# A change to a kernel

A Trainium2 kernel in Tile. Each change is traced through the code before it is run; then its result is given, and at the end why.

## The inputs

From the reference program:

~~~python
D_MODEL = 1024
BATCH = 1
SEQ = 1024
DEPTH = 1
DEC_BATCH = 8
DEC_SEQ = 1
PAST_LEN = 8192
PAGE_SIZE = 128
D_MIX = D_MODEL
D_GDN = D_MIX // 2
D_SGU = D_MIX - D_GDN
GDN_HEADS = 4
GDN_DK = D_GDN // GDN_HEADS
GDN_DV = D_GDN // GDN_HEADS
GDN_CHUNK = 64
CONV_W = 4
D_QKV = 3 * D_GDN
SGU_HEADS = 4
SGU_DH = D_SGU // SGU_HEADS
SGU_CHUNK = 128
D_FF = 4 * D_MODEL
D_PLE = 256
D_IN = D_QKV + D_GDN + 2 * GDN_HEADS + 2 * D_SGU
EPS = 1e-6
kernel_name = 'hybrid_gdn_chunkmlp_decode_step'
_first_inputs = setup_inputs
_narrow_inputs = setup_inputs
~~~

The reference program's inputs, by name, type and shape:

~~~text
x_prompt: float32 [1, 1024, 1024]
x_sample: float32 [8, 1, 1024]
state_conv: float32 [1, 8, 3, 1536]
state_gdn: float32 [1, 8, 4, 128, 128]
p_prompt: float32 [1, 1, 1024, 256]
p_sample: float32 [1, 8, 1, 256]
g_mix: float32 [1, 1024]
w_in: float32 [1, 1024, 3080]
w_conv: float32 [1, 4, 1536]
a_log: float32 [1, 4]
dt_bias: float32 [1, 4]
gdn_norm: float32 [1, 128]
sgu_ln_g: float32 [1, 512]
sgu_ln_b: float32 [1, 512]
w_s: float32 [1, 4, 128, 128]
b_s: float32 [1, 4, 128]
w_out: float32 [1, 1024, 1024]
g_ff: float32 [1, 1024]
w_up: float32 [1, 1024, 4096]
w_down: float32 [1, 4096, 1024]
g_ple: float32 [1, 1024]
w_ple: float32 [1, 256, 1024]
w_ple_gate: float32 [1, 1024, 1024]
g_final: float32 [1024]
~~~

## The kernel

This version passes the check below. Parts that the changes do not touch are left out, as marked.

~~~python
from contextlib import ExitStack
import concourse.bass as bass
import concourse.tile as tile
from concourse import mybir
from concourse._compat import with_exitstack
from concourse.masks import make_identity
F32 = mybir.dt.float32
F32R = mybir.dt.float32r
I32 = mybir.dt.int32
AF = mybir.ActivationFunctionType
ALU = mybir.AluOpType
AX = mybir.AxisListType
# ... lines 13 to 18 stand in the diff
D = 1024
KD = D // P
NH = 4
NU = T // P
DIN = 3080
DFF = 4096
DPLE = 256
EPS = 1e-6
PRI = 1000
# ... lines 28 to 37 stand in the diff
    tc: tile.TileContext,
    x_prompt,
    x_sample,
# ... lines 41 to 69 left out
):
    nc = tc.nc
    V, S, G, PE, SY = nc.vector, nc.scalar, nc.gpsimd, nc.tensor, nc.sync
    def pool(name, bufs=1, space=None):
        kw = {} if space is None else {"space": space}
        if space is not DRAM:
            kw["reuse_waits"] = "tile"
        return tc.tile_pool(name=name, bufs=bufs, **kw)
# ... lines 78 to 81 left out
    sr = ctx.enter_context(pool("sr"))
    sl = ctx.enter_context(pool("sl"))
    dram = ctx.enter_context(pool("dram", 1, DRAM))
    ident = cst.tile([P, P], F32, name="ident")
    make_identity(nc, ident)
    ones = cst.tile([P, P], F32, name="ones")
    G.memset(ones, 1.0)
    RA = [act.tile([P, NT], F32R, name=f"ra{i}") for i in range(16)]
# ... lines 90 to 98 left out
        S.activation(dst[0], src, AF.Copy, scale=gain)
        V.scalar_tensor_tensor(dst[1], in0=src, scalar=gain, in1=f32(dst[0]), op0=ALU.mult, op1=ALU.subtract)
    def load_w(src, hi_eng=S, lo_eng=V, prio=PRI):
        a, b = src.shape[1], src.shape[2]
        st = wst.tile([P, 1024], F32, tag="st", name="st")
        hi = wsp.tile([P, 1024], F32R, tag="whi", name="whi")
        lo = wsp.tile([P, 1024], F32R, tag="wlo", name="wlo")
        with tc.high_priority(prio):
            SY.dma_start(st.rearrange("p (a b) -> p a b", a=a), src)
            split(hi[:, :], lo[:, :], st[:, :], hi_eng, lo_eng)
        return hi.rearrange("p (a b) -> p a b", a=a), lo.rearrange("p (a b) -> p a b", a=a)
    gps = [None]
    def gemm_steps(whi, wlo, xs, evac, blocks=range(NB)):
        nk = len(whi)
        for n in blocks:
            o, w = BLK[n]
            ps = gps[0].tile([P, BW], F32, tag="g", name="g")
            for k in range(nk):
                xh, xl = xs[k][0][:, o : o + w], xs[k][1][:, o : o + w]
# ... lines 118 to 128 stand in the diff
    clock = [0.0]
    tasks = []
    def spawn(gen, delay=0.0):
        tasks.append([clock[0] + delay, gen])
    def wake():
        for t in list(tasks):
            while t in tasks and t[0] <= clock[0]:
# ... lines 136 to 147 left out
    def rsqrt(pl, out, a, tag):
        sh = list(a.shape)
        i = pl.tile(sh, I32, tag=tag + "i", name=tag + "i")
        t = pl.tile(sh, F32, tag=tag + "t", name=tag + "t")
        V.tensor_single_scalar(i, a.bitcast(I32), 1, ALU.logical_shift_right)
        V.tensor_scalar(i, i, -1, 0x5F3759DF, op0=ALU.mult, op1=ALU.add)
        r = i.bitcast(F32)
        for n in range(3):
            V.scalar_tensor_tensor(t, in0=r, scalar=-0.5, in1=a, op0=ALU.mult, op1=ALU.mult)
            V.tensor_mul(t, t, r)
            V.scalar_tensor_tensor(out if n == 2 else r, in0=t, scalar=1.5, in1=r, op0=ALU.add, op1=ALU.mult)
    xfm_d = dram.tile([KD, P, NT], F32, name="xfm_d")
    row_d = dram.tile([16, 1152], F32, name="row_d")
    gc_d = dram.tile([NH, T], F32, name="gc_d")
    rb_d = dram.tile([NH, T], F32, name="rb_d")
    inv_d = dram.tile([2, NH, 4, NU, 32, 32], F32, name="inv_d")
    ck_d = dram.tile([NH, NU, P, 5, P], F32, name="ck_d")
    us_d = dram.tile([32, P], F32, name="us_d")
    or_d = dram.tile([NH, P, T], F32, name="or_d")
    vs_d = dram.tile([NH, P, NT], F32, name="vs_d")
# ... lines 168 to 180 stand in the diff
            tg, nb = (("kt", 1), ("vt", 1), ("dt", 1), ("va", 1), ("at", 2), ("at", 2), ("sf", 2), ("sf", 2), ("kp", 1))[c]
            t = sr.tile([P, NT], F32, tag=tg, bufs=nb, name="xt")[:, :D]
            r = P if c < NU else TS
            SY.dma_start(t[:r], x_prompt[0, c * P : (c + 1) * P, :] if c < NU else x_sample[:, 0, :])
            xt.append((t, r, c))
# ... lines 186 to 191 left out
        units = [j * 512 + h * P for h in range(NH) for j in range(3)]
# ... lines 193 to 202 left out
        ps = prx.tile([P, 81], F32, tag="rB", bufs=1, name="vT")
# ... lines 204 to 208 left out
        triu = mc.tile([P, P], F32, name="triu")
        G.affine_select(triu, ones, pattern=[[1, P]], compare_op=ALU.is_ge, fill=0.0, base=0, channel_multiplier=-1)
        mneg = mc.tile([P, P], F32, name="mneg")
        V.tensor_scalar(mneg, triu, -1.0, 1e30, op0=ALU.add, op1=ALU.mult)
        nega = mc.tile([P, NH], F32, name="nega")
        SY.dma_start(nega, a_log[0].partition_broadcast(P))
        dtb = mc.tile([P, NH], F32, name="dtb")
# ... lines 216 to 221 stand in the diff
        for n, (o, w) in enumerate(BLK):
            c0, c1 = o // P, (o + w + P - 1) // P
            while len(xt) < min(c1 + 3, NU + 1):
                load_x(len(xt))
            for t, r, c in xt[c0:c1]:
                junk = pro.tile([P, D], F32, tag="junk", bufs=1, name="junk")
                S.activation(junk[:r], t[:r], AF.Square, accum_out=ssx[:r, c : c + 1])
            prio = tc.high_priority(2 * PRI)
            prio.__enter__()
            sc_ = slice(c0, c1)
# ... lines 232 to 241 left out
            for k in range(KD):
# ... lines 243 to 249 left out
                if k % 4 != 3:
                    S.copy(xf[:, :w], ps[:, :w])
                else:
                    V.tensor_copy(xf[:, :w], ps[:, :w])
                S.copy(RA[2 * k][:, o : o + w], xn[:, :w])
                (V if k % 4 == 1 else G).tensor_sub(RA[2 * k + 1][:, o : o + w], xn[:, :w], f32(RA[2 * k][:, o : o + w]))
                SY.dma_start(xfm_d[k, :, o : o + w], xf[:, :w])
        xs = [(RA[2 * k], RA[2 * k + 1]) for k in range(KD)]
        prx_cm.__exit__(None, None, None)
        pro_cm.__exit__(None, None, None)
# ... lines 260 to 265 stand in the diff
        gg = mc.tile([P, NH, 16], F32, name="gg")
        gc = mc.tile([P, 64], F32, name="gc")
        ngc = mc.tile([P, 32], F32, name="ngc")
        eg = mc.tile([P, 64], F32, name="eg")
        el = mc.tile([P, 32], F32, name="el")
# ... lines 271 to 276 stand in the diff
            S.copy(bgs.rearrange("p a b -> p (a b)"), zero)
            G.tensor_copy(bgs[:, :, 0:8], bgw)
            G.tensor_sub(bgs[:, :, 8:16], bgw, f32(bgs[:, :, 0:8]))
            bgt = sr.tile([16, NT], F32, tag="dt", name="bgt")
            for n, (o, w) in enumerate(BLK):
                ps = gps[0].tile([P, BW], F32, tag="g", name="g")
# ... lines 283 to 290 left out
        def gates(bgt):
# ... lines 292 to 322 left out
            PE.matmul(ps[:, 32:], lhsT=ones, rhs=gflat, start=True, stop=True)
            V.tensor_copy(gc, ps)
            V.tensor_scalar_mul(ngc, ps[:, :32], -1.0)
            S.activation(eg, gc, AF.Exp)
# ... lines 327 to 329 left out
            yield 0.6
            ps = pst("gcT", (32, P))
            PE.transpose(ps, gc[:, :32], ident)
# ... lines 333 to 338 stand in the diff
        tail = mc.tile([P, 12, 12], F32, name="tail")
        ainv = mc.tile([P, 1024], F32, name="ainv")
        xinv = mc.tile([P, 1024], F32, name="xinv")
        def gemm_units(*evacs):
            ws = []
            for _ in evacs:
                ws.append(wq[ui[0]])
# ... lines 346 to 353 left out
        def conv_in(j, h):
            pre = sl.tile([P, NT + 4], F32, tag="pre", bufs=2, name="pre")
            V.memset(pre[:, 0:3], 0.0)
            def evac(ps, n, o, w):
                S.copy(pre[:, 3 + o : 3 + o + w], ps[:, :w])
            return pre, evac
        def conv(j, h, pre, dst):
            m = j * NH + h
            S.activation(dst, pre[:, 0:T], AF.Copy, scale=cw[:, 0, m : m + 1])
            for t in range(1, 4):
# ... lines 364 to 370 stand in the diff
            conv(j, h, pre, dst)
        def transposes(src, u0, name, **kw):
            ps = pst(name, **kw)
            for a in range(4):
                PE.transpose(ps[:, a * P : (a + 1) * P], src[:, (u0 + a) * P : (u0 + a + 1) * P], ident)
# ... lines 376 to 433 stand in the diff
            with tc.high_priority(PRI):
                V.tensor_mul(at, at, dt)
            yield KK
            for u in range(0, NU, 2):
                ps = pst("kk")
                for a in range(2):
                    c = slice((u + a) * P, (u + a + 1) * P)
                    PE.matmul(ps[:, a * 256 : a * 256 + 256], lhsT=k[:, c], rhs=kq[:, :, c], start=True, stop=True)
                for a in range(2):
                    c = slice((u + a) * P, (u + a + 1) * P)
                    r = rk[:, u + a : u + a + 1]
                    V.scalar_tensor_tensor(at[:, c], in0=ps[:, a * 256 : a * 256 + P], scalar=r, in1=at[:, c],
                                           op0=ALU.mult, op1=ALU.mult)
# ... lines 447 to 454 stand in the diff
            for b in range(4):
                SY.dma_start(inv_d[0, h, b].rearrange("u s c -> s u c"),
                             at3[32 * b : 32 * b + 32, :, 32 * b : 32 * b + 32])
            SY.dma_start(ainv[hp, :], inv_d[0, h].rearrange("b u s c -> (b u) (s c)"))
            A = ainv[hp, :].rearrange("p (s c) -> p s c", c=32)
            X = xinv[hp, :].rearrange("p (i j) -> p i j", j=32)
            G.memset(xinv[hp, :], 0.0)
            G.memset(xinv[hp, :][:, 0:1024:33], 1.0)
            for j in range(31):
                m = 31 - j
                w = j + 1
                t = tn.tile([P, 256], F32, tag="it", bufs=2, name="it")
                tv = t[hp, : m * w].rearrange("p (i c) -> p i c", c=w)
                a = A[:, j, j + 1 :][:, :, None].to_broadcast([32, m, w])
                x = X[:, j : j + 1, :w].to_broadcast([32, m, w])
# ... lines 470 to 476 stand in the diff
            G.memset(sf, 0.0)
            G.memset(t64[0:64], 0.0)
            Q = [slice(32 * b, 32 * b + 32) for b in range(4)]
            td = [t64[Q[0], :, 0:32], t64[Q[1], :, 32:64], t64[Q[2], :, 0:32], t64[Q[3], :, 0:32]]
            for b in range(4):
                SY.dma_start(td[b], inv_d[1, h, b].rearrange("u i j -> i u j"))
            for b in range(4):
                V.transpose(sf3[Q[b], :, Q[b]], td[b])
# ... lines 485 to 579 stand in the diff
            V.tensor_mul(f, rq, rq)
            V.tensor_mul(oss, oss, f)
            V.tensor_scalar(oss, oss, 1.0 / P, EPS, op0=ALU.mult, op1=ALU.add)
            rsqrt(sm, f[:, :], oss[:, :], "ro")
            V.tensor_mul(f, f, rq)
            g["f"] = f
        def gdn_out(h):
            hi, lo = RA[8 + 2 * h], RA[9 + 2 * h]
            f = gs[h]["f"]
            for u0 in (0, 4, 8):
                w = 512 if u0 < 8 else TS
                cs = slice(u0 * P, u0 * P + w)
                z = tn.tile([P, 512], F32, tag="zt", bufs=2, name="zt")
                SY.dma_start(z[:, :w], zs_d[h, :, cs])
                if u0 < 8:
                    o = tn.tile([P, 512], F32, tag="sq", bufs=2, name="oh")
                    SY.dma_start(o, or_d[h, :, cs])
                    V.tensor_mul(v3(o), v3(o), f[:, u0 : u0 + 4, None].to_broadcast([P, 4, P]))
                    yield 4.0
                    ps = transposes(o, 0, "oT")
                else:
                    ps = og[:, h * TS : h * TS + TS]
                V.scalar_tensor_tensor(z[:, :w], in0=ps, scalar=gdnn, in1=z[:, :w], op0=ALU.mult, op1=ALU.mult)
# ... lines 603 to 618 stand in the diff
                conv(0, h, qp[0], kq[:, 1, :T])
                conv(1, h, kp[0], kq[:, 0, :T])
# ... lines 621 to 629 stand in the diff
                S.activation(t[:, o : o + w], ps[:, :w], func)
            yield from gemm_units(evac)
            SY.dma_start(dst, t)
# ... lines 633 to 643 stand in the diff
                    PE.transpose(ps[:11, b * P : b * P + P], tail[:, a * 4 + b, 0:11], ident)
                tr = sr.tile([11, 512], F32, tag="va", name="tr")
                V.tensor_copy(tr, ps[:11, :])
                SY.dma_start(conv_prompt[0, 0, :, a * 512 : a * 512 + 512], tr[0:3, :])
# ... lines 648 to 653 stand in the diff
                SY.dma_start(hist, state_conv[0, :, :, a * 512 : a * 512 + 512].rearrange("t j f -> (t j) f"))
                yield 3.0
                ps = pst("hT", (P, 96))
                for b in range(4):
                    m = a * 4 + b
                    PE.transpose(ps[:, b * 24 : b * 24 + 24], hist[:, b * P : (b + 1) * P], ident[:24, :24])
                V.tensor_copy(xx[:, a * 4 : a * 4 + 4, :, 0:3], ps.rearrange("p (m t j) -> p m t j", m=4, j=3))
            V.tensor_copy(xx[:, :, :, 3], tail[:, :, 3:11])
            sa = mc.tile([P, 3, NH, TS], F32, name="sa")
            sb = mc.tile([P, 3, NH, TS], F32, name="sb")
            saf = sa.rearrange("p j h t -> p (j h) t")
            sbf = sb.rearrange("p j h t -> p (j h) t")
            for j in range(4):
                wj = cw[:, j, :, None].to_broadcast([P, 12, TS])
                dst = saf if j == 0 else sbf
# ... lines 669 to 681 left out
            dq = mc.tile([P, 32], F32, name="dq")
            rsf = rs.rearrange("p a b -> p (a b)")
            V.tensor_scalar_add(rsf, ps[:, :64], 1e-6)
            rsqrt(mc, rsf, rsf, "rs")
# ... lines 686 to 688 left out
            V.tensor_mul(dq, dq, rs[:, 1, :])
            V.tensor_mul(kq_s[:, :, 0], sk_, rs[:, 1, :])
            V.tensor_mul(kq_s[:, :, 1], sq_, rs[:, 0, :])
# ... lines 692 to 698 stand in the diff
                    PE.matmul(ps[:, 2 * r : 2 * r + 2], lhsT=s0[:, t, :], rhs=kq_s[:, r, :], start=True, stop=True)
            btf = mc.tile([P, 32], F32, name="btf")
            V.tensor_copy(btf.rearrange("p (h t) -> p h t", h=NH), beta[:, :, NU:])
            so = mc.tile([P, 32, 2], F32, name="so")
            V.tensor_mul(so, ps.rearrange("p (r j) -> p r j", j=2), egf[:, :, None].to_broadcast([P, 32, 2]))
            su = mc.tile([P, 32], F32, name="su")
# ... lines 705 to 710 left out
            ps = pst("so", (P, 32))
            PE.matmul(ps, lhsT=ones, rhs=pr[:, 0, :], start=True, stop=True)
            V.tensor_scalar(rs[:, 0, :], ps, 1.0 / P, EPS, op0=ALU.mult, op1=ALU.add)
            rsqrt(mc, rs[:, 1, :], rs[:, 0, :], "rt")
            V.tensor_mul(og, og, rs[:, 1, :])
            yield 1.0
            ps = pst("uT", (32, P))
            PE.transpose(ps, su, ident)
            sur = mc.tile([32, P], F32, name="sur")
            V.tensor_copy(sur, ps)
# ... lines 721 to 743 stand in the diff
                vc = tn.tile([P, NH, P], F32, tag="sq", bufs=2, name="vc")
                SY.dma_start(vc[:, :, :r], vs_d[:, :, c * P : c * P + r].rearrange("j p c -> p j c"))
                yield 2.5
                for j in range(NH):
                    PE.transpose(ps[:r, j * P : j * P + P], vc[:, j, :r], ident)
                if c == NU:
                    vt = mc.tile([TS, 512], F32, name="vg8")
                else:
                    if c % 2 == 0:
                        vt2 = sr.tile([P, 2, 512], F32, tag=("kt", "vt", "dt", "va")[c // 2], name="vg")
                    vt = vt2[:, c % 2, :]
                st6 = sm.tile([P, 6], F32, tag="st6", name="st6")
                mv = sm.tile([P, 2], F32, tag="mv", name="mv")
                V.bn_stats(st6[:r], ps[:r])
                V.bn_aggr(mv[:r], st6[:r])
                rv = sm.tile([P, 1], F32, tag="rv", name="rv")
                V.tensor_scalar_add(mv[:r, 1:2], mv[:r, 1:2], EPS)
                rsqrt(sm, rv[:r], mv[:r, 1:2], "rl")
                V.tensor_scalar(vt[:r], ps[:r], mv[:r, 0:1], rv[:r], op0=ALU.subtract, op1=ALU.mult)
# ... lines 763 to 768 stand in the diff
                hs = slice(h * P, h * P + P)
                for c0 in (0, 4):
                    ps = pst("mx")
                    for a in range(4):
                        PE.matmul(ps[:, a * P : a * P + P], lhsT=vgs[c0 + a][:, hs], rhs=wsT[:, h, :], start=True, stop=True)
                    mt = tn.tile([P, 512], F32, tag="zt", bufs=2, name="mt")
                    V.tensor_add(v3(mt[:, :]), v3(ps[:, :]), bsb[:, h : h + 1, :].to_broadcast([P, 4, P]))
                    cs = slice(c0 * P, c0 * P + 512)
                    G.tensor_mul(us[h][:, cs], us[h][:, cs], mt)
                    yield 1.0
                ps = pst("ms", (P, TS))
                PE.matmul(ps, lhsT=vgs[NU][:TS, hs], rhs=i8[:, h, :], start=True, stop=True)
                V.scalar_tensor_tensor(us[h][:, T:NT], in0=ps, scalar=bsb[:, h, 0:1], in1=us[h][:, T:NT],
                                       op0=ALU.add, op1=ALU.mult)
        us = []
# ... lines 784 to 806 stand in the diff
                sv3 = load_s0(r4 // TS)
                G.tensor_mul(sv3, sv3, egf[:, r4 : r4 + 8, None].to_broadcast([P, 8, P]))
# ... lines 809 to 814 stand in the diff
            for _ in range(2):
                xk = sl.tile([P, 2, NT], F32, tag="kq", bufs=2, name="x1")
                X1 += [xk[:, 0, :], xk[:, 1, :]]
            X1 += [sl.tile([P, NT], F32, tag="fo", bufs=2, name="x1") for _ in range(2)]
            for m in range(KD):
                SY.dma_start(X1[m], xfm_d[m])
            RB = [sr.tile([P, NT], F32R, tag=t, bufs=b, name="rb")
                  for t, b in (("at", 2), ("at", 2), ("sf", 2), ("sf", 2), ("dt", 1), ("kp", 1), ("kt", 1), ("vt", 1))]
            XN = [(RA[2 * m], RA[2 * m + 1]) if m < 4 else (RB[2 * m - 8], RB[2 * m - 7]) for m in range(KD)]
            def out_half(half):
                xs = [(RA[8 * half + 2 * k], RA[8 * half + 2 * k + 1]) for k in range(4)]
                r0 = 512 * (1 - half)
                for m2 in range(4):
# ... lines 828 to 830 left out
                    for m in (2 * m2, 2 * m2 + 1):
                        c = slice((m % 2) * P, (m % 2) * P + P)
                        def evo(ps, n, o, w):
                            b = slice(o, o + w)
# ... lines 835 to 837 left out
                        yield from gemm_steps([whi[:, k, c] for k in range(4)], [wlo[:, k, c] for k in range(4)], xs, evo)
            def out_src(half, m):
                r0 = 512 * (1 - half)
# ... lines 841 to 850 stand in the diff
    wst2 = ctx.enter_context(pool("wst2"))
    gps[0] = ctx.enter_context(pool("psg2", 4, PSUM))
    pss = ctx.enter_context(pool("pss2", 4, PSUM))
# ... lines 854 to 866 left out
    def stage():
        n = len(staged)
        if n < len(plan):
            st = (wst if n % 2 else wst2).tile([P, 1024], F32, tag="st", name="st")
# ... lines 871 to 873 left out
    def halves():
        n = len(ready)
        if n < len(plan):
            hi = wsp.tile([P, 1024], F32R, tag="whi", name="whi")
            lo = wsp.tile([P, 1024], F32R, tag="wlo", name="wlo")
# ... lines 879 to 890 left out
    def unit(xs, evac, blocks=range(NB)):
# ... lines 892 to 901 left out
    def tok_stat(ss, power, chunks=range(NU + 1)):
        ps = pss.tile([P, 16], F32, tag="s2", name="ms")
# ... lines 904 to 914 left out
        else:
            rsqrt(tp, tok[:, :], tok[:, :], "rp")
        return tok
    def row_stat(ss, out, i, power):
        tok = tok_stat(ss, power)
        ps = pss.tile([P, P], F32, tag="s2", name="msT")
        PE.transpose(ps[:9, :], tok, ident)
        row = tp.tile([9, P], F32, tag="row", bufs=1, name="row")
# ... lines 923 to 934 stand in the diff
        for j in range(4):
            hi, lo = RA[8 + 2 * j], RA[9 + 2 * j]
            def evu(ps, n, o, w):
# ... lines 938 to 940 left out
                S.activation(hi[:, o : o + w], t[:, :w], AF.Square)
                V.tensor_mul(q[:, :w], t[:, :w], t[:, :w])
                V.tensor_sub(lo[:, o : o + w], q[:, :w], f32(hi[:, o : o + w]))
            unit(xs, evu)
            hs.append((hi, lo))
        for m2 in range(4):
            whi, wlo = next_w()
            for m in (2 * m2, 2 * m2 + 1):
                c = slice((m % 2) * P, (m % 2) * P + P)
                def evd(ps, n, o, w):
# ... lines 951 to 953 left out
                    (V if b == 7 else G).tensor_add(xv, xv, t[:, :w])
                    if b == 7:
# ... lines 956 to 961 stand in the diff
        SY.dma_start(st, w_ple[0, k * P : (k + 1) * P, :])
        split(wpl[k][0][:, :], wpl[k][1][:, :], st[:, :], S, V)
    pp = [(RA[8 + 2 * k], RA[9 + 2 * k]) for k in range(2)]
    for n, (o, w) in enumerate(BLK):
        pt = []
        for c in range(o // P, (o + w + P - 1) // P):
            t = tp.tile([P, DPLE], F32, tag="pt", bufs=4, name="pt")
            r = P if c < NU else TS
# ... lines 970 to 972 left out
            ps = pss.tile([P, 512], F32, tag="s2", name="pT")
# ... lines 974 to 981 left out
        ps = pss.tile([P, BW], F32, tag="s2", name="em")
# ... lines 983 to 995 left out
                ps = pss.tile([P, 512], F32, tag="s2", name="yT")
# ... lines 997 to 1003 left out
    for blocks in ((0, 1), (2,)):
        for m in range(KD):
            def evg(ps, n, o, w):
# ... lines 1007 to 1010 left out
                xv = X1[m][:, o : o + w]
                G.tensor_add(xv, xv, t[:, :w])
# ... lines 1013 to 1018 stand in the diff
    "dt_bias", "gdn_norm", "sgu_ln_g", "sgu_ln_b", "w_s", "b_s", "w_out", "g_ff", "w_up", "w_down", "g_ple", "w_ple",
    "w_ple_gate", "g_final",
]
_OUTS = [
    (1, T, D), (TS, 1, D), (1, 1, 3, 1536), (1, 1, NH, P, P), (1, TS, 3, 1536), (1, TS, NH, P, P), (1, TS, 1, 512),
]
def kernel(**inputs):
    import numpy as _np
    import concourse.bacc as _bacc
    import concourse.tile as _tile
    from concourse.bass_utils import run_bass_kernel_spmd as _run
    nc = _bacc.Bacc("TRN2", target_bir_lowering=False, num_devices=1)
    arrays, args = {}, []
    for name in _INS:
        a = _np.ascontiguousarray(inputs[name])
        arrays[f"in_{name}"] = a
# ... lines 1035 to 1041 stand in the diff
~~~

## The check

Each version is built for the chip and then run in the instruction-level simulator with its race detector on. The run must end, and the outputs must be finite and agree with the reference within bounds. A version can fail by a data race, a semaphore race, a deadlock, NaN or inf, wrong values, a read of memory that it has not written, or a refusal by the build. The simulator fills memory that was never written with NaN and refuses most reads of bytes that still belong to an earlier tile. Tile gives a tile its slot at its first write; tiles of one tag take their slots in the order in which the code first writes them, while other ready work may be reordered; a deadlock over slots is found when the kernel is built.

## Change 1, to the kernel above

~~~diff
--- before.py
+++ after.py
@@ -13,6 +13,7 @@
 PSUM = bass.MemoryType.PSUM
 DRAM = bass.MemoryType.DRAM
 P = 128
+mark = lambda *a: None
 T = 1024
 TS = 8
 NT = T + TS
@@ -28,10 +29,13 @@
 BLK = [(0, 384), (384, 384), (768, 264)]
 BW = 384
 NB = len(BLK)
-HOP = 1.1
-CONV = 12.0
+HOP = 0.9
+CONV = 9.0
 KK = 15.0
-RB_W = 5.0
+PP = 3
+MRG = 1.8
+INV = 49.0
+RB_W = 8.0
 @with_exitstack
 def trunk_step_kernel(
     ctx: ExitStack,
@@ -118,11 +122,10 @@
                 PE.matmul(ps[:, :w], lhsT=whi[k], rhs=xh, start=(k == 0), stop=False)
                 PE.matmul(ps[:, :w], lhsT=wlo[k], rhs=xh, start=False, stop=False)
                 PE.matmul(ps[:, :w], lhsT=whi[k], rhs=xl, start=False, stop=(k == nk - 1))
-                if k % 2 == 1:
-                    if k == nk - 1:
-                        with tc.high_priority(PRI):
-                            evac(ps, n, o, w)
-                    yield 6 * w * 0.000425
+                if k == nk - 1:
+                    with tc.high_priority(PRI):
+                        evac(ps, n, o, w)
+                yield 3 * w * 0.000425
     def gemm(whi, wlo, xs, evac, blocks=range(NB)):
         for _ in gemm_steps(whi, wlo, xs, evac, blocks):
             pass
@@ -168,13 +171,13 @@
     zs_d = dram.tile([NH, P, NT], F32, name="zs_d")
     with ExitStack() as mix:
         mc = mix.enter_context(pool("mc"))
-        gps[0] = mix.enter_context(pool("psg", 2, PSUM))
+        gps[0] = mix.enter_context(pool("psg", 6 - PP, PSUM))
         sm = mix.enter_context(pool("sm", 2))
-        def pst(name, shape=(P, 512), tag="pp", bufs=2):
+        def pst(name, shape=(P, 512), tag="pp", bufs=PP):
             return pss.tile(list(shape), F32, tag=tag, bufs=bufs, name=name)
         pro_cm = pool("pro")
         pro = pro_cm.__enter__()
-        prx_cm = pool("prx", 5, PSUM)
+        prx_cm = pool("prx", PP + 1, PSUM)
         prx = prx_cm.__enter__()
         xt = []
         def load_x(c):
@@ -216,6 +219,7 @@
         SY.dma_start(dtb, dt_bias[0].partition_broadcast(P))
         S.activation(nega, nega, AF.Exp)
         V.tensor_scalar_mul(nega, nega, -1.0)
+        mark(nc, 'x')
         ssx = pro.tile([P, 9], F32, name="ssx")
         V.memset(ssx, 1.0)
         rstd = pro.tile([P, 9], F32, name="rstd")
@@ -260,6 +264,7 @@
         tn = mix.enter_context(pool("tn", 3))
         pss = mix.enter_context(pool("pss", 1, PSUM))
         psc = mix.enter_context(pool("psc", 1, PSUM))
+        mark(nc, 'units')
         ui = [0]
         bgw = mc.tile([P, KD, 8], F32, name="bgw")
         beta = mc.tile([P, NH, 16], F32, name="beta")
@@ -271,6 +276,7 @@
         egs = mc.tile([P, NH, TS], F32, name="egs")
         SY.dma_start(bgw, w_in[0, :, 2048:2056].rearrange("(k p) m -> p k m", p=P), allow_slow_non_contiguous=True)
         def gate_inputs():
+            mark(nc, 'bg')
             bgs = sr.tile([P, KD, P], F32R, tag="kt", name="bgs")
             zero = sr.tile([P, KD * P], F32, tag="vt", name="zero")
             V.memset(zero, 0.0)
@@ -333,6 +339,7 @@
             gcr = mc.tile([32, P], F32, name="gcr")
             V.tensor_copy(gcr, ps)
             SY.dma_start(gc_d.rearrange("h (u c) -> (h u) c", c=P), gcr)
+            gated.append(1)
         def prefetch(i):
             if i < len(units):
                 wq.append(load_w(in_src(units[i]), prio=PRI))
@@ -364,7 +371,7 @@
                 V.scalar_tensor_tensor(dst, in0=pre[:, t : t + T], scalar=cw[:, t, m : m + 1], in1=dst,
                                        op0=ALU.mult, op1=ALU.add)
             S.activation(dst, dst, AF.Silu)
-            V.tensor_copy(tail[:, m, 0:11], pre[:, T : T + 11])
+            G.tensor_copy(tail[:, m, 0:11], pre[:, T : T + 11])
         def conv_unit(j, h, dst):
             pre, evac = conv_in(j, h)
             yield from gemm_units(evac)
@@ -376,58 +383,54 @@
             return ps
         def v3(ap):
             return ap.rearrange("p (u c) -> p u c", c=P)
-        def gdn_prep(h, kq, vf):
+        gs = {}
+        gated = []
+        scanned = []
+        def ck_put(h, j, t):
+            SY.dma_start(ck_d[h, :, :, j, :].rearrange("u p c -> p u c"), v3(t))
+        def gdn_gates(h, kq):
             q, k = kq[:, 1, :T], kq[:, 0, :T]
-            ktok = sr.tile([P, T], F32, tag="kt", name="ktok")
-            vtok = sr.tile([P, T], F32, tag="vt", name="vtok")
-            ss = sm.tile([P, 2, NU], F32, tag="ss", name="ss")
             hb = slice(h * NU, h * NU + NU)
-            bt = beta[:, h, :NU]
-            for u0 in (0, 4):
-                cs = slice(u0 * P, u0 * P + 512)
-                for j, src in ((0, k), (1, q)):
-                    ps = transposes(src, u0, "kT")
-                    sq = tn.tile([P, 512], F32, tag="sq", bufs=2, name="sq")
-                    S.activation(sq, ps, AF.Square)
-                    if j == 0:
-                        S.copy(ktok[:, cs], ps)
-                    V.tensor_reduce(ss[:, j, u0 : u0 + 4], v3(sq), axis=AX.X, op=ALU.add)
-                ps = transposes(vf, u0, "vT")
-                V.tensor_mul(v3(vtok[:, cs]), v3(ps), bt[:, u0 : u0 + 4, None].to_broadcast([P, 4, P]))
-                yield 1.5
-            SY.dma_start(ck_d[h, :, :, 0, :].rearrange("u p c -> p u c"), v3(vtok))
-            ssf = ss.rearrange("p a b -> p (a b)")
-            V.tensor_scalar_add(ssf, ssf, 1e-6)
-            rkq = sm.tile([P, 2, NU], F32, tag="rkq", bufs=4, name="rkq")
-            rsqrt(sm, rkq.rearrange("p a b -> p (a b)"), ssf, "rk")
-            rk = rkq[:, 0, :]
-            V.tensor_scalar_mul(rkq[:, 1, :], rkq[:, 1, :], P ** -0.5)
+            ck_put(h, 0, k)
+            dt = sr.tile([P, T], F32, tag="dt", name="dt")
+            SY.dma_start(dt, gc_d[h, :].partition_broadcast(P))
+            ps = pst("ss", (P, 16))
+            for j, src in ((0, k), (1, q)):
+                sq = []
+                for u0 in (0, 4):
+                    sq.append(tn.tile([P, 512], F32, tag="sq", bufs=2, name="sq"))
+                    S.activation(sq[-1], src[:, u0 * P : u0 * P + 512], AF.Square)
+                yield 1.0
+                for u in range(NU):
+                    PE.matmul(ps[:, j * NU + u : j * NU + u + 1], lhsT=sq[u // 4][:, u % 4 * P : u % 4 * P + P],
+                              rhs=ones[:, 0:1], start=True, stop=True)
+            ssf = sm.tile([P, 2 * NU], F32, tag="ss", name="ssf")
+            V.tensor_scalar_add(ssf, ps, 1e-6)
+            rkq = sm.tile([P, 2 * NU], F32, tag="rkq", bufs=4, name="rkq")
+            rsqrt(sm, rkq, ssf, "rk")
+            rk, rq = rkq[:, :NU], rkq[:, NU:]
+            V.tensor_scalar_mul(rq, rq, P ** -0.5)
             rkb = sm.tile([P, NU], F32, tag="rkb", name="rkb")
-            V.tensor_mul(rkb, rk, bt)
-            rke = sm.tile([P, NU], F32, tag="rke", name="rke")
-            V.tensor_mul(rke, rkb, eg[:, hb])
-            rkl = sm.tile([P, NU], F32, tag="rkl", name="rkl")
+            V.tensor_mul(rkb, rk, beta[:, h, :NU])
+            nrke = sm.tile([P, NU], F32, tag="nrke", bufs=4, name="nrke")
+            V.scalar_tensor_tensor(nrke, in0=rkb, scalar=-1.0, in1=eg[:, hb], op0=ALU.mult, op1=ALU.mult)
+            rkl = sm.tile([P, NU], F32, tag="rkl", bufs=4, name="rkl")
             V.tensor_mul(rkl, rk, el[:, hb])
+            gs[h] = dict(rq=rq, nrke=nrke, rkl=rkl)
             yield RB_W
             ps = pst("rbT", (NU, P))
             PE.transpose(ps, rkb, ident)
             rbr = sm.tile([NU, P], F32, tag="rbr", name="rbr")
             V.tensor_copy(rbr, ps)
             SY.dma_start(rb_d[h : h + 1, :].rearrange("o (u c) -> (o u) c", c=P), rbr)
-            kp = sr.tile([P, NT], F32, tag="kp", name="kp")
-            for t, r, j in ((kp[:, :T], rke, 1), (ktok[:, :], rkl, 3)):
-                V.tensor_mul(v3(t), v3(ktok[:, :]), r[:, :, None].to_broadcast([P, NU, P]))
-                SY.dma_start(ck_d[h, :, :, j, :].rearrange("u p c -> p u c"), v3(t))
             at = sr.tile([P, T], F32, tag="at", bufs=2, name="at")
             SY.dma_start(at, rb_d[h, :].partition_broadcast(P))
-            dt = sr.tile([P, T], F32, tag="dt", name="dt")
-            SY.dma_start(dt, gc_d[h, :].partition_broadcast(P))
-            qe = sr.tile([P, T], F32, tag="va", name="qe")
+            qe = sr.tile([P, NT], F32, tag="kp", name="qe")[:, :T]
             S.activation(qe, dt, AF.Exp)
             V.tensor_mul(qe, qe, q)
-            SY.dma_start(ck_d[h, :, :, 2, :].rearrange("u p c -> p u c"), v3(qe))
+            ck_put(h, 1, qe)
             with tc.high_priority(PRI):
-                G.tensor_add(v3(dt[:, :]), v3(dt[:, :]), mneg[:, None, :].to_broadcast([P, NU, P]))
+                V.tensor_add(v3(dt[:, :]), v3(dt[:, :]), mneg[:, None, :].to_broadcast([P, NU, P]))
             for u in range(NU):
                 c = slice(u * P, u * P + P)
                 S.activation(dt[:, c], dt[:, c], AF.Exp, bias=ngc[:, h * NU + u : h * NU + u + 1])
@@ -447,8 +450,25 @@
                     V.scalar_tensor_tensor(dt[:, c], in0=ps[:, a * 256 + P : a * 256 + 256], scalar=r, in1=dt[:, c],
                                            op0=ALU.mult, op1=ALU.mult)
                 yield 1.0
-            SY.dma_start(ck_d[h, :, :, 4, :].rearrange("u p c -> p u c"), v3(dt[:, :]))
-            return dict(at=at, rq=rkq[:, 1, :])
+            ck_put(h, 4, dt[:, :])
+            return at
+        def gdn_values(h, kq, vf):
+            ktok = sr.tile([P, T], F32, tag="kt", name="ktok")
+            vtok = sr.tile([P, T], F32, tag="vt", name="vtok")
+            for u0 in (0, 4):
+                for j, (src, dst) in enumerate(((kq[:, 0, :T], ktok), (vf, vtok))):
+                    ps = transposes(src, u0, "kT")
+                    for a in range(4):
+                        u = u0 + a
+                        c = slice(u * P, u * P + P)
+                        if j == 0:
+                            V.tensor_scalar_mul(dst[:, c], ps[:, a * P : a * P + P], gs[h]["rkl"][:, u : u + 1])
+                        else:
+                            S.mul(dst[:, c], ps[:, a * P : a * P + P], beta[:, h, u : u + 1])
+                    yield 1.0
+            ck_put(h, 2, ktok[:, :])
+            ck_put(h, 3, vtok[:, :])
+            gs[h]["values"] = True
         def gdn_inverse(h, at):
             hp = slice(32 * h, 32 * h + 32)
             at3 = v3(at)
@@ -470,7 +490,8 @@
                 G.tensor_mul(tv, a, x)
                 G.tensor_sub(X[:, j + 1 :, :w], X[:, j + 1 :, :w], tv)
             SY.dma_start(inv_d[1, h].rearrange("b u s c -> (b u) (s c)"), xinv[hp, :])
-            yield 42.0
+            yield INV
+            mark(nc, f'mrg{h}')
             sf = sr.tile([P, T], F32, tag="sf", bufs=2, name="sf")
             sf3 = v3(sf)
             t64 = sm.tile([P, NU, 64], F32, tag="t64", bufs=1, name="t64")
@@ -485,95 +506,82 @@
             xp = sm.tile([P, NU, 64], F32, tag="xp", bufs=1, name="xp")
             def j32(ap):
                 return ap.rearrange("p (u j) -> p u j", j=32)
-            ps = pst("m1", tag="pm", bufs=1)
+            ps = pst("m1")
             for a in (0, 2):
                 b = a + 1
                 for u in range(NU):
                     PE.matmul(ps[Q[b], u * 32 : u * 32 + 32], lhsT=at3[Q[a], u, Q[b]], rhs=td[a][:, u, :],
                               start=True, stop=True)
-                V.tensor_copy(xp[Q[b], :, :32], j32(ps[Q[b], : NU * 32]))
-            yield 1.1
-            ps = pst("m2", tag="pm", bufs=1)
+                S.copy(xp[Q[b], :, :32], j32(ps[Q[b], : NU * 32]))
+            yield MRG
+            ps = pst("m2")
             for a in (0, 2):
                 b = a + 1
                 for u in range(NU):
                     PE.matmul(ps[Q[a], u * 32 : u * 32 + 32], lhsT=xp[Q[b], u, :32], rhs=sf3[Q[b], u, Q[b]],
                               start=True, stop=True)
-                V.tensor_scalar_mul(sf3[Q[a], :, Q[b]], j32(ps[Q[a], : NU * 32]), -1.0)
-            yield 1.1
-            ps = pst("m3", tag="pm", bufs=1)
+                S.mul(sf3[Q[a], :, Q[b]], j32(ps[Q[a], : NU * 32]), -1.0)
+            yield MRG
+            ps = pst("m3")
             for u in range(NU):
                 PE.matmul(ps[Q[1], u * 32 : u * 32 + 32], lhsT=sf3[Q[1], u, Q[1]], rhs=xp[Q[1], u, :32],
                           start=True, stop=True)
-            V.tensor_scalar_mul(t64[Q[1], :, :32], j32(ps[Q[1], : NU * 32]), -1.0)
+            S.mul(t64[Q[1], :, :32], j32(ps[Q[1], : NU * 32]), -1.0)
             yield 0.9
             lo, hi = slice(0, 64), slice(64, 128)
-            ps = pst("m4", tag="pm", bufs=1)
+            ps = pst("m4")
             for u in range(NU):
                 PE.matmul(ps[hi, u * 64 : u * 64 + 64], lhsT=at3[lo, u, hi], rhs=t64[lo, u, :], start=True, stop=True)
             x2 = sm.tile([P, NU, 64], F32, tag="xp2", bufs=1, name="xp2")
-            V.tensor_copy(x2[hi], ps[hi, :].rearrange("p (u j) -> p u j", j=64))
-            yield 1.2
-            ps = pst("m5", tag="pm", bufs=1)
+            S.copy(x2[hi], ps[hi, :].rearrange("p (u j) -> p u j", j=64))
+            yield MRG
+            ps = pst("m5")
             for u in range(NU):
                 PE.matmul(ps[lo, u * 64 : u * 64 + 64], lhsT=x2[hi, u, :], rhs=sf3[hi, u, hi], start=True, stop=True)
-            V.tensor_scalar_mul(sf3[lo, :, hi], ps[lo, :].rearrange("p (u j) -> p u j", j=64), -1.0)
-            yield 1.2
+            S.mul(sf3[lo, :, hi], ps[lo, :].rearrange("p (u j) -> p u j", j=64), -1.0)
+            yield MRG
             return sf
         def gdn_scan(h, g, sf):
             st = None
             oss = sm.tile([P, NU], F32, tag="oss", bufs=4, name="oss")
-            cks = []
-            def uw_of(u):
+            for u in range(NU):
                 c = slice(u * P, u * P + P)
+                us = slice(u, u + 1)
                 ck = tn.tile([P, 5, P], F32, tag="ck", bufs=3, name="ck")
                 SY.dma_start(ck, ck_d[h, u])
-                ps = psc.tile([P, 2, P], F32, tag="uw", name="uw")
-                PE.matmul(ps[:, 0, :], lhsT=sf[:, c], rhs=ck[:, 0, :], start=True, stop=True)
+                k, qe, kl, vt, attn = (ck[:, j, :] for j in range(5))
+                ca = psc.tile([P, 2, P], F32, tag="ca", name="ca")
+                cb = psc.tile([P, 2, P], F32, tag="cb", name="cb")
                 if u:
-                    PE.matmul(ps[:, 1, :], lhsT=ck[:, 1, :], rhs=sf[:, c], start=True, stop=True)
-                uw = tn.tile([P, 2, P], F32, tag="uw", bufs=3, name="uw")
-                if u:
-                    S.copy(uw, ps)
-                else:
-                    S.copy(uw[:, 0, :], ps[:, 0, :])
-                cks.append((ck, uw))
-            uw_of(0)
-            yield 1.0
-            for u in range(NU):
-                c = slice(u * P, u * P + P)
-                ck, uw = cks[u]
-                qe, kl, attn = (ck[:, j, :] for j in (2, 3, 4))
-                ch = psc.tile([P, 2, P], F32, tag="ch", name="ch")
-                if u:
-                    PE.matmul(ch[:, 0, :], lhsT=uw[:, 1, :], rhs=st, start=True, stop=True)
-                    vn = tn.tile([P, P], F32, tag="vn", bufs=2, name="vn")
+                    PE.matmul(ca[:, 0, :], lhsT=k, rhs=st, start=True, stop=True)
+                    r = tn.tile([P, P], F32, tag="R", bufs=2, name="R")
                     with tc.high_priority(PRI):
-                        V.tensor_sub(vn, uw[:, 0, :], ch[:, 0, :])
+                        V.scalar_tensor_tensor(r, in0=ca[:, 0, :], scalar=g["nrke"][:, us], in1=vt, op0=ALU.mult, op1=ALU.add)
+                    vt = r[:, :]
                     yield HOP
-                else:
-                    vn = uw[:, 0, :]
-                cs = psc.tile([P, P], F32, tag="cs", name="cs")
-                PE.matmul(cs, lhsT=kl, rhs=vn, start=True, stop=True)
+                PE.matmul(cb[:, 0, :], lhsT=sf[:, c], rhs=vt, start=True, stop=True)
+                vn = tn.tile([P, P], F32, tag="vn", bufs=2, name="vn")
+                with tc.high_priority(PRI):
+                    S.copy(vn, cb[:, 0, :])
+                yield HOP
+                PE.matmul(ca[:, 1, :], lhsT=kl, rhs=vn, start=True, stop=True)
                 s2 = tn.tile([P, P], F32, tag="st", bufs=2, name="st")
                 with tc.high_priority(PRI):
                     if u:
                         V.scalar_tensor_tensor(s2, in0=st, scalar=eg[:, 32 + h * NU + u : 33 + h * NU + u],
-                                               in1=cs, op0=ALU.mult, op1=ALU.add)
+                                               in1=ca[:, 1, :], op0=ALU.mult, op1=ALU.add)
                     else:
-                        V.tensor_copy(s2, cs)
+                        V.tensor_copy(s2, ca[:, 1, :])
                 if u:
-                    PE.matmul(ch[:, 1, :], lhsT=qe, rhs=st, start=True, stop=False)
-                PE.matmul(ch[:, 1, :], lhsT=attn, rhs=vn, start=(u == 0), stop=True)
+                    PE.matmul(cb[:, 1, :], lhsT=qe, rhs=st, start=True, stop=False)
+                PE.matmul(cb[:, 1, :], lhsT=attn, rhs=vn, start=(u == 0), stop=True)
                 oc = tn.tile([P, P], F32, tag="oc", name="oc")
-                S.copy(oc, ch[:, 1, :])
+                S.copy(oc, cb[:, 1, :])
                 oq = tn.tile([P, P], F32, tag="oq", bufs=1, name="oq")
-                S.activation(oq, ch[:, 1, :], AF.Square, accum_out=oss[:, u : u + 1])
+                S.activation(oq, cb[:, 1, :], AF.Square, accum_out=oss[:, us])
                 SY.dma_start(or_d[h, :, c], oc)
                 st = s2
-                if u + 1 < NU:
-                    uw_of(u + 1)
-                    yield HOP
+                yield HOP
             SY.dma_start(gdn_prompt[0, 0, h], st)
             rq = g["rq"]
             f = sm.tile([P, NU], F32, tag="of", bufs=4, name="of")
@@ -603,16 +611,28 @@
                 split(hi[:, cs], lo[:, cs], z[:, :w], S, V)
                 if u0 < 8:
                     yield 1.5
-        gs = {}
-        def chain(h, kq, vf):
-            g = gs[h] = yield from gdn_prep(h, kq, vf)
+        def chain(h, kq):
+            mark(nc, f'prep{h}')
+            while not gated:
+                yield 0.5
+            at = yield from gdn_gates(h, kq)
+            mark(nc, f'inv{h}')
+            sf = yield from gdn_inverse(h, at)
+            while len(scanned) < h or "values" not in gs[h]:
+                yield 0.5
+            mark(nc, f'scan{h}')
+            yield from gdn_scan(h, gs[h], sf)
+            scanned.append(h)
+        def values(h, kq, vf):
+            while h not in gs:
+                yield 0.5
+            yield from gdn_values(h, kq, vf)
             if h == NH - 1:
                 spawn(sample(), 8.0)
-            sf = yield from gdn_inverse(h, g["at"])
-            yield from gdn_scan(h, g, sf)
+                spawn(sgu(), 25.0)
         def head(h):
             kq = sl.tile([P, 2, NT], F32, tag="kq", bufs=2, name="kq")
-            vf = sr.tile([P, T], F32, tag="va", name="vf")
+            mark(nc, f'q{h}')
             if h == 0:
                 qp, kp = conv_in(0, h), conv_in(1, h)
                 yield from gemm_units(qp[1], kp[1])
@@ -621,9 +641,13 @@
                 yield from gate_inputs()
             else:
                 yield from conv_unit(0, h, kq[:, 1, :T])
+                mark(nc, f'k{h}')
                 yield from conv_unit(1, h, kq[:, 0, :T])
+            spawn(chain(h, kq), CONV)
+            mark(nc, f'v{h}')
+            vf = sr.tile([P, T], F32, tag="va", name="vf")
             yield from conv_unit(2, h, vf[:, :])
-            spawn(chain(h, kq, vf), CONV)
+            spawn(values(h, kq, vf), CONV)
         def spill_unit(func, dst):
             t = sl.tile([P, NT], F32, tag="fo", bufs=2, name="fo")
             def evac(ps, n, o, w):
@@ -633,11 +657,15 @@
         og = mc.tile([P, 32], F32, name="og")
         kq_s = mc.tile([P, 32, 2], F32, name="kq_s")
         egf = egs.rearrange("p h t -> p (h t)")
-        def load_s0(h):
-            t = sr.tile([P, TS, P], F32, tag=("kt", "vt")[h % 2], name="s0")
+        def load_s0(h, early=False):
+            if early:
+                t = sl.tile([P, NT + 4], F32, tag="pre", bufs=2, name="s0")[:, :T].rearrange("p (t v) -> p t v", t=TS)
+            else:
+                t = sr.tile([P, TS, P], F32, tag=("kt", "vt")[h % 2], name="s0")
             SY.dma_start(t, state_gdn[0, :, h].rearrange("t k v -> k t v"))
             return t
         def sample():
+            mark(nc, 'convout')
             for a in range(3):
                 ps = pst("tl")
                 for b in range(4):
@@ -648,6 +676,7 @@
                 SY.dma_start(conv_sample[0, :, 2, a * 512 : a * 512 + 512], tr[3:11, :])
                 yield 1.5
             SY.dma_start(conv_sample[0, :, 0:2, :], state_conv[0, :, 1:3, :])
+            mark(nc, 'sample')
             xx = mc.tile([P, 12, TS, 4], F32, name="xx")
             for a in range(3):
                 hist = sr.tile([24, 512], F32, tag="va", name="hist")
@@ -692,7 +721,7 @@
             yield 4.0
             ps = pst("sk", (P, 64))
             for h in range(NH):
-                s0 = load_s0(h)
+                s0 = load_s0(h, True)
                 yield 4.0
                 for t in range(TS):
                     r = h * TS + t
@@ -721,23 +750,11 @@
             SY.dma_start(us_d[:, :], sur)
         vgs = []
         def sgu():
-            gb = xinv.rearrange("p (a b) -> p a b", a=2)
+            mark(nc, 'sguc')
+            gb = sr.tile([P, NT], F32, tag="kp", name="gb")[:, :1024].rearrange("p (a b) -> p a b", a=2)
             SY.dma_start(gb[:, 0, :], sgu_ln_g[0].partition_broadcast(P))
             SY.dma_start(gb[:, 1, :], sgu_ln_b[0].partition_broadcast(P))
-            wsT = ainv[:, 0:512].rearrange("p (h t) -> p h t", h=NH)
-            w00 = mc.tile([TS, NH], F32, name="w00")
-            bsb = ainv[:, 512:1024].rearrange("p (h t) -> p h t", h=NH)
-            SY.dma_start(bsb, b_s[0].partition_broadcast(P))
-            SY.dma_start(w00, w_s[0, :, 0, 0:1].rearrange("h o -> (h o)").partition_broadcast(TS), allow_slow_non_contiguous=True)
-            wsn = sr.tile([P, NH, P], F32, tag="dt", name="wsn")
-            SY.dma_start(wsn, w_s[0].rearrange("h t s -> t h s"))
-            yield 3.0
-            ps = pst("wT")
-            for h in range(NH):
-                PE.transpose(ps[:, h * P : h * P + P], wsn[:, h, :], ident)
-            V.tensor_mul(wsT, ps.rearrange("p (h t) -> p h t", h=NH), triu[:, None, :].to_broadcast([P, NH, P]))
-            i8 = mc.tile([TS, NH, TS], F32, name="i8")
-            V.tensor_mul(i8, ident[:TS, None, :TS].to_broadcast([TS, NH, TS]), w00[:, :, None].to_broadcast([TS, NH, TS]))
+            mark(nc, 'sgu')
             for c in range(NU + 1):
                 r = P if c < NU else TS
                 ps = pst("sT")
@@ -763,6 +780,26 @@
                 G.tensor_mul(vt[:r], vt[:r], gb[:r, 0, :])
                 G.tensor_add(vt[:r], vt[:r], gb[:r, 1, :])
                 vgs.append(vt)
+            sgu_done.append(1)
+        sgu_done = []
+        def sgu_mix():
+            mark(nc, 'sgumix')
+            wsT = ainv[:, 0:512].rearrange("p (h t) -> p h t", h=NH)
+            w00 = mc.tile([TS, NH], F32, name="w00")
+            bsb = ainv[:, 512:1024].rearrange("p (h t) -> p h t", h=NH)
+            SY.dma_start(bsb, b_s[0].partition_broadcast(P))
+            SY.dma_start(w00, w_s[0, :, 0, 0:1].rearrange("h o -> (h o)").partition_broadcast(TS), allow_slow_non_contiguous=True)
+            wsn = sr.tile([P, NT], F32, tag="at", bufs=2, name="wsn")[:, :512].rearrange("p (h s) -> p h s", h=NH)
+            SY.dma_start(wsn, w_s[0].rearrange("h t s -> t h s"))
+            yield 3.0
+            ps = pst("wT")
+            for h in range(NH):
+                PE.transpose(ps[:, h * P : h * P + P], wsn[:, h, :], ident)
+            V.tensor_mul(wsT, ps.rearrange("p (h t) -> p h t", h=NH), triu[:, None, :].to_broadcast([P, NH, P]))
+            i8 = mc.tile([TS, NH, TS], F32, name="i8")
+            V.tensor_mul(i8, ident[:TS, None, :TS].to_broadcast([TS, NH, TS]), w00[:, :, None].to_broadcast([TS, NH, TS]))
+            while not sgu_done:
+                yield 1.0
             yield 8.0
             SY.dma_start(sgu_v_sample[0, :, 0, :], vgs[NU][:TS])
             for h in range(NH):
@@ -784,23 +821,27 @@
         def u_unit(j, t):
             def evu(ps, n, o, w):
                 S.activation(t[:, o : o + w], ps[:, :w], AF.Gelu_apprx_tanh)
+            mark(nc, f'us{j}')
             yield from gemm_units(evu)
         def in_projection():
             for h in range(NH):
                 yield from head(h)
             for j in range(NH):
+                mark(nc, f'vs{j}')
                 yield from spill_unit(AF.Gelu_apprx_tanh, vs_d[j])
             for j in range(NH):
                 if j % 2 == 0:
                     uk = sl.tile([P, 2, NT], F32, tag="kq", bufs=2, name="uk")
                 us.append(uk[:, j % 2, :])
                 yield from u_unit(j, us[j])
-            spawn(sgu(), 4.0)
+            spawn(sgu_mix(), 4.0)
             for h in range(NH):
+                mark(nc, f'z{h}')
                 yield from spill_unit(AF.Silu, zs_d[h])
         with tc.manual_schedule(engines={mybir.EngineType.PE}):
             weave(in_projection())
             drain()
+            mark(nc, 'sampB')
             for r4 in range(0, 32, 8):
                 ub = sr.tile([P, 8, P], F32, tag="va", name="ub")
                 SY.dma_start(ub, us_d[r4 : r4 + 8, :].partition_broadcast(P))
@@ -809,6 +850,7 @@
                 G.tensor_mul(ub, ub, kq_s[:, r4 : r4 + 8, 0:1].to_broadcast([P, 8, P]))
                 G.tensor_add(sv3, sv3, ub)
                 SY.dma_start(gdn_sample[0, :, r4 // TS].rearrange("t k v -> k t v"), sv3)
+            mark(nc, 'oper')
             for h in range(NH):
                 split(RA[2 * h][:, :], RA[2 * h + 1][:, :], us[h], S, V)
             X1 = [sl.tile([P, NT], F32, tag="pre", bufs=2, name="x1") for _ in range(2)]
@@ -841,10 +883,12 @@
                 return w_out[0, r0 : r0 + 512, m * 256 : m * 256 + 256].rearrange("(k p) m -> p k m", p=P)
             out_plan = [out_src(half, m) for half in range(2) for m in range(4)]
             wq_out = [load_w(out_plan.pop(0))]
+            mark(nc, 'outp0')
             for h in range(NH):
                 spawn(gdn_out(h), 5.0 * h)
             weave(out_half(0))
             drain()
+            mark(nc, 'outp1')
             weave(out_half(1))
     x1p = ctx.enter_context(pool("x1p"))
     tp = ctx.enter_context(pool("tp", 3))
@@ -923,12 +967,14 @@
         V.tensor_copy(row, ps[:9, :])
         SY.dma_start(row_d[i : i + 1, :].rearrange("o (a b) -> (o a) b", a=9), row)
         SY.dma_start(out, row_d[i, :NT].partition_broadcast(P))
+    mark(nc, 'outp')
     ss = x1p.tile([P, NT], F32, name="ss")
     rr = x1p.tile([P, NT], F32, name="rr")
     for m in range(KD):
         for o, w in BLK:
             add_ss(m, slice(o, o + w))
     xs = XN
+    mark(nc, 'mlp')
     row_stat(ss, rr, 1, -1)
     for b in range(8):
         hs = []
@@ -956,6 +1002,7 @@
                         split_gain((xs[m][0][:, o : o + w], xs[m][1][:, o : o + w]), xv, gple[:, m : m + 1])
                         add_ss(m, slice(o, o + w))
                 gemm([whi[:, k, c] for k in range(4)], [wlo[:, k, c] for k in range(4)], hs, evd)
+    mark(nc, 'ple')
     wpl = [(x1p.tile([P, D], F32R, name=f"wpl_h{k}"), x1p.tile([P, D], F32R, name=f"wpl_l{k}")) for k in range(2)]
     for k in range(2):
         st = tp.tile([P, D], F32, tag="yo", bufs=2, name="st")
@@ -1013,6 +1060,7 @@
                 add_ss(m, slice(o, o + w))
                 S.activation(xv, xv, AF.Copy, scale=gfin[:, m : m + 1])
             unit(xs, evg, blocks)
+        mark(nc, f'fin{blocks[0]}')
         final(range(BLK[blocks[0]][0] // P, (sum(BLK[blocks[-1]]) + P - 1) // P))
 _INS = [
     "x_prompt", "x_sample", "state_conv", "state_gdn", "p_prompt", "p_sample", "g_mix", "w_in", "w_conv", "a_log",
@@ -1035,7 +1083,7 @@
         args.append(nc.dram_tensor(f"in_{name}", a.shape, mybir.dt.from_np(a.dtype), kind="ExternalInput").ap())
     for i, shape in enumerate(_OUTS):
         args.append(nc.dram_tensor(f"out_{i}", shape, F32, kind="ExternalOutput").ap())
-    with _tile.TileContext(nc, schedule_with_timeline_sim=True) as tc:
+    with _tile.TileContext(nc) as tc:
         trunk_step_kernel(tc, *args)
     r = _run(nc, [arrays], core_ids=[0])
     return tuple(r.results[0][f"out_{i}"] for i in range(len(_OUTS)))
~~~

### Trace

1. The hunks, in order:
 - `mark` is a lambda that emits nothing. HOP, CONV, MRG, INV and RB_W are schedule constants; PP sets the `bufs` of PSUM pools.
 - `gemm_steps` yields per k instead of per pair.
 - PSUM pools become psg `6 - PP`, pp `bufs=PP` and prx `PP + 1`.
 - `gated` is appended at the end of `gates`, and the `tail` copy moves to G.
 - `gdn_prep` is split into `gdn_gates` (tags dt, sq, at, kp) and `gdn_values` (kt, vt).
 - The merge tiles m1 to m5 use tag pp and S copies.
 - `gdn_scan` uses psc tags ca and cb with a new recurrence.
 - `chain` and `values` are separate tasks. `values(3)` spawns `sample` at +8 and `sgu` at +25.
 - `load_s0` gets an early form on tag pre.
 - `sgu` takes gb from kp. `sgu_mix` takes wsn from at and waits for `sgu_done`.
 - `in_projection` spawns `sgu_mix` where it used to spawn `sgu`.
 - `TileContext` loses its timeline flag.

2. PSUM banks. In the prologue: psg 3, the prx default tag 4 and `rB` 1, which is 8. In the mixer: g 3, pp 3, ca 1 and cb 1, which is 8. The Trainium skill's PSUM page gives 8 banks of 2 KiB. `ca` and `cb` are [P,2,P] fp32, 1 KiB each. The sum fits on the printed tags.

3. Do the groups in one bank clear each other's bits? `ss` writes 16 single-column groups, each start and stop, so nothing accumulates later. In `cb`, half 0 is a closed group before half 1 opens with `qe` (start=True, stop=False). The `attn` matmul follows with start=False and no start lies between them. At u=0, `start=(u == 0)` opens the group. No partial sum is lost.

4. Algebra of the scan. Trip 0: vt is beta·v, vn = inverse·vt, and the state is klᵀ·vn. Trip 4: r = nrke·(k·st) + vt with nrke = -rk·beta·eg, which equals the old W term moved before the inverse. Slot order in `ck_d`: 0 k, 1 qe, 2 ktok scaled by rkl, 3 vtok, 4 dt, which matches the unpacking `k, qe, kl, vt, attn`. Trip 7 ends with `gdn_prompt`. `scanned` and `"values"` gate the scan, so `ck_d` is written in code before it is read. This holds.

5. The ss reduction: lhsT is a [P,128] slice of the squares and rhs is `ones[:, 0:1]`, giving a per-token sum over channels in column j*8+u. All 16 columns are written before `V.tensor_scalar_add(ssf, ps, 1e-6)`. The operands are SBUF in and PSUM out, which is legal for TensorE. The S multiplies read PSUM and write SBUF, also legal.

6. Tag at has two slots. Could `at` of chain 2 wait on chain 0 behind PE order? One unit yields 8·3·1032·0.000425 = 10.53, so a head takes 31.6. With S the spawn time of chain 0, its last `at3` reader (m4) comes near S + 9 + 2 + 8 + 15 + 4 + 49 + 4.5 = S + 91.5. Chain 2 reaches its KK matmuls near S + 63.2 + 34 = S + 97. m4 precedes them on PE, unless the unseen gate yields delay chain 0 by over 5. Nothing printed shows a cycle.

7. Tag sq is held across `yield 1.0` in `gdn_gates`. The competing user `vc` belongs to `sgu`, which is spawned only after `values(3)`. That task itself waits for `gs[3]`, set after the squares are consumed. Closed by `while h not in gs`.

8. Tag va: `hist` in `sample` must come before the long-held `vg` of `sgu`. `sample` starts 8 after `values(3)` ends and is past its three hist tiles by 8 + 4.5 + 9 = 21.5. `sgu` starts at 25. Tag pre: s0 comes after the last conv of head 3, so those slots come free.

9. Moved read: who writes `vs_d` before `sgu` reads it? The read is `SY.dma_start(vc[:, :, :r], vs_d[:, :, c * P : c * P + r].rearrange("j p c -> p j c"))`. It takes all four j for chunk c. The only writer is `spill_unit(AF.Gelu_apprx_tanh, vs_d[j])`, whose `SY.dma_start(dst, t)` stands after the whole unit. Previously `sgu` was spawned by `in_projection` after all vs and us units, so every write preceded it in the code. Now only the clock separates them.

10. Clock of the read. Let T0 be the end of head 3's v unit.
 - `spawn(values(3), CONV)` starts at T0 + 9.
 - `chain(3)` was spawned at T0 - 10.53 + 9 = T0 - 1.53 and sets `gs[3]` after two yields of 1.0, at T0 + 0.47. `values(3)` therefore does not wait.
 - It has four `yield 1.0` (two u0 by two j) and ends at T0 + 13.
 - `spawn(sgu(), 25.0)` gives T0 + 38, plus at most one step of 0.49 at the spawn.

11. Clock of the writes. vs0 ends at T0 + 10.5, vs1 at 21.1, vs2 at 31.6 and vs3 at 42.1. `sgu` runs as soon as `t[0] <= clock[0]`, about 38 to 38.5, during the vs3 gemm. Its first steps are the gb DMAs, `pst("sT")` and `vc`, with no yield before the DMA of c = 0.
 - Would rounding each yield up to a main step save it? Steps of 0.49 make 1.0 into at most 1.47. That ends `values` near T0 + 15.3 and starts `sgu` near T0 + 40.8, still before 42.1.
 - The body of `wake` is partly left out, but both readings of it give the same order.

12. Effect. The DMA for c = 0 is traced before the DMA writing `vs_d[3]`. Tile gives this read no dependency on a write that the code has not yet made, so the read takes bytes of `vs_d[3]` that nobody has written. Chunk 1 comes 2.5 later, near T0 + 40.5, and has the same defect. The simulator's fill is NaN. If the read itself is not refused, it goes through `PE.transpose` into `ps`, then into `bn_stats`, `rv` and `vt`, so tokens 0 to 127 become NaN and spread through the mix. `while not sgu_done` guards the mix against `sgu`, but nothing guards `sgu` against the spills.

13. Weighing. Banks, accumulation flags, the scan algebra and the tags sq, va and pre close. Tag at has margin. The `vs_d` read placed about 4 clock units before its last writer follows from fixed constants, not from engine timing, and is met on every schedule. The forecast is NaN carried from never-written DRAM into the SGU path. The underlying fault is an unwritten read, so G is the near alternative.

Verdict before the run: it produces NaN or inf (chance of passing: 15 in 100).

### Result

The version produced NaN or inf.

~~~text
NonfiniteError: vs_d_106 has 16384 nan elements, 25%
~~~

## Trying a fix

Steps 9 to 12 found this fault. In `vs_d_106`, 16384 NaN at 25% is 128·128 of the 4·128·128 elements that the chunk 0 read takes: the unwritten `vs_d[3]`. `sgu` must wait until all four spill DMAs stand in the code; a longer delay would only guess.

~~~diff
--- before.py
+++ after.py
@@ -750,5 +750,8 @@
             SY.dma_start(us_d[:, :], sur)
         vgs = []
+        spilled = []
         def sgu():
+            while len(spilled) < NH:
+                yield 0.5
             mark(nc, 'sguc')
             gb = sr.tile([P, NT], F32, tag="kp", name="gb")[:, :1024].rearrange("p (a b) -> p a b", a=2)
@@ -830,4 +833,5 @@
                 mark(nc, f'vs{j}')
                 yield from spill_unit(AF.Gelu_apprx_tanh, vs_d[j])
+                spilled.append(1)
             for j in range(NH):
                 if j % 2 == 0:
~~~

The flag follows the DMA of each spill, so every `vs_d` read now comes after its four writes in the code. `sgu` moves from about T0 + 38 to T0 + 42, still after the hist tiles and likely done before `sgu_mix` near T0 + 88. No tile or bank is added. The risk is a second fault in the new scan or sample code that the early stop hid, since the traced slots and algebra close. Chance of passing: 84 in 100.

The patched version passed the check.

The run confirms that `sgu` may not read `vs_d` before all four spills are traced, and that no second fault was hidden; it does not test the slot estimates one by one, and the patched version was not run on a chip. The flag cures the fault. It places `sgu`'s start, the gb loads included, after the last spill to `vs_d` in the code. Spawning `sgu` in `in_projection` after the loop over `spill_unit(AF.Gelu_apprx_tanh, vs_d[j])` would also place every write before the reads.

## Why change 1 failed

The deciding rule is the check's: memory that was never written holds NaN. Tile orders a read only after writes that already stand in the code.

Before the change, `spawn(sgu(), 4.0)` stood after the vs and us loops, so every spill to `vs_d` was traced before `sgu` existed.

A chip would be harmed too (not run): the read would take whatever HBM held. The Trainium skill's DMA page leaves the ordering of two DMAs to a completion wait, and nothing makes this read wait for the later write.

The trace in hindsight. The forecast before the run was right. Steps 9 to 11 decided it, and they hold: one reader of all four heads, one writer per head, and a read placed ahead of the last write with yields rounded up or not.

Step 11 rests partly on the left-out body of `wake`, but tests both readings. Step 12's chunk 1 "near T0 + 40.5" holds only without rounding; the message does not settle it. The message stops at `vs_d`, so the spread through `bn_stats` was not observed. Step 6 leaves the unseen gate yields open; the patched version keeps those lines and passes.

To carry over. When a task that reads a DRAM buffer is spawned from another task with a fixed delay instead of after the loop that writes the buffer, compare its first read with the last write on the kernel's own clock. A read traced before its write gets no dependency on that write.
